# A change to a kernel

A Trainium2 kernel in raw Bass. Each change is traced through the code before it is run; then its result is given, and at the end why.

## The inputs

From the reference program:

~~~python
D_MODEL = 1024
BATCH = 1
SEQ = 512
DEPTH = 1
A_HEADS = 8
A_HEAD_DIM = 128
A_WIDTH = A_HEADS * A_HEAD_DIM
IDX_HEADS = 8
IDX_DIM = 64
TOPK_MAX = 256
Q_BLOCK = 64
B_HEADS = 8
B_KEY_DIM = 128
B_VAL_DIM = 128
B_QK_WIDTH = B_HEADS * B_KEY_DIM
B_V_WIDTH = B_HEADS * B_VAL_DIM
CONV_WIDTH = 4
CHUNK = 64
ROPE_THETA = 500000.0
ROPE_FRACTION = 4
EPS = 1e-6
SPLIT_SIZES = (A_WIDTH, A_WIDTH, A_WIDTH, A_WIDTH,
               IDX_HEADS * IDX_DIM, IDX_DIM, IDX_HEADS,
               B_QK_WIDTH, B_QK_WIDTH, B_V_WIDTH, B_V_WIDTH, B_HEADS, B_HEADS,
               D_MODEL, D_MODEL)
D_IN = 4 * A_WIDTH + IDX_HEADS * IDX_DIM + IDX_DIM + IDX_HEADS + 2 * B_QK_WIDTH + 2 * B_V_WIDTH + 2 * B_HEADS + 2 * D_MODEL
kernel_name = "hybrid_dsa_gdn_gated_merge_block"
_drawn_inputs = setup_inputs
def setup_inputs(seed: int = 0) -> dict:
    key = jax.random.key(seed)
    ks = jax.random.split(key, 20)
    nrm = jax.random.normal
    d = D_MODEL
    conv_ch = 2 * B_QK_WIDTH + B_V_WIDTH
    dt = jnp.exp(jax.random.uniform(ks[10], (DEPTH, B_HEADS), minval=np.log(1e-3), maxval=np.log(1e-1)))
    return {
        "x": nrm(ks[0], (BATCH, SEQ, d), jnp.float32),
        "c": nrm(ks[1], (BATCH, d), jnp.float32),
        "positions": (jnp.arange(SEQ, dtype=jnp.int32)[None, :]
                      + jax.random.randint(ks[2], (BATCH, 1), 0, 1024, dtype=jnp.int32)),
        "w_ada": nrm(ks[3], (DEPTH, d, 3 * d), jnp.float32) * (0.5 * d ** -0.5),
        "b_ada": nrm(ks[4], (DEPTH, 3 * d), jnp.float32) * 0.01,
        "pre_norm_gain": 1.0 + 0.05 * nrm(ks[5], (DEPTH, d), jnp.float32),
        "post_norm_gain": 1.0 + 0.05 * nrm(ks[6], (DEPTH, d), jnp.float32),
        "w_in": nrm(ks[7], (DEPTH, d, D_IN), jnp.float32) * d ** -0.5,
        "idx_k_ln_gain": 1.0 + 0.05 * nrm(ks[8], (DEPTH, IDX_DIM), jnp.float32),
        "idx_k_ln_bias": 0.02 * nrm(ks[9], (DEPTH, IDX_DIM), jnp.float32),
        "dn_conv_w": nrm(ks[11], (DEPTH, CONV_WIDTH, conv_ch), jnp.float32) * CONV_WIDTH ** -0.5,
        "dn_a_log": jnp.log(jax.random.uniform(ks[12], (DEPTH, B_HEADS), minval=1.0, maxval=16.0)),
        "dn_dt_bias": dt + jnp.log(-jnp.expm1(-dt)),
        "dn_norm_gain": 1.0 + 0.05 * nrm(ks[13], (DEPTH, B_VAL_DIM), jnp.float32),
        "w_a_out": nrm(ks[14], (DEPTH, A_WIDTH, d), jnp.float32) * A_WIDTH ** -0.5,
        "w_b_out": nrm(ks[15], (DEPTH, B_V_WIDTH, d), jnp.float32) * B_V_WIDTH ** -0.5,
        "w_o": nrm(ks[16], (DEPTH, d, d), jnp.float32) * d ** -0.5,
    }
def setup_inputs(seed=0):
    import zlib
    import numpy as np
    out = dict(_drawn_inputs(seed))
    spreads = {}
    factors = {'b_ada': 3.62, 'idx_k_ln_gain': 4.176, 'idx_k_ln_bias': 6.978, 'dn_norm_gain': 2.752}
    for name, (base, spread) in spreads.items():
        noise = np.random.default_rng([zlib.crc32(name.encode()), seed]).standard_normal(out[name].shape)
        drawn = base * np.exp(spread * noise) if base else spread * noise
        out[name] = __import__('jax').numpy.asarray(drawn.astype(out[name].dtype))
    for name, factor in factors.items():
        out[name] = (out[name] * factor).astype(out[name].dtype)
    return out
~~~

## The kernel

This version passes the check below. Parts that the changes do not touch are left out, as marked.

~~~python
from contextlib import ExitStack
import numpy as np
import concourse.bass as bass
from concourse import mybir
ALU = mybir.AluOpType
ACT = mybir.ActivationFunctionType
AX_X = mybir.AxisListType.X
F32 = mybir.dt.float32
F32R = mybir.dt.float32r
BF16 = mybir.dt.bfloat16
I32 = mybir.dt.int32
P = 128
D = 1024
S = 512
KT = D // P
NT = S // P
HEADS = 8
HD = 128
IDX_HEADS, IDX_DIM = 8, 64
TOPK = min(256, S // 4)
CONV = 4
# ... lines 22 to 41 left out
R_CONV, R_GAIN, R_BADA, R_C = 0, CONV * 24, CONV * 24 + 8, CONV * 24 + 24
R2_LNG, R2_LNB, R2_NG, R2_ALOG, R2_DT = 0, 1, 2, 8, 16
C_SIGN, C_EYE, C_FREQ = 0, 2, 2 + 16 * 16
# ... lines 45 to 48 left out
GROUPS = 5
# ... lines 50 to 110 left out
    at = C_FREQ
# ... lines 112 to 120 left out
        self.sem, self.steps, self.made = sem, list(steps), 0
        assert len(set(self.steps)) == len(self.steps)
    def at(self, step, h=0):
        return self.sem, h * len(self.steps) + (self.steps.index(step) + 1)
    def inc(self, step):
        assert self.steps[self.made % len(self.steps)] == step, (step, self.steps[self.made % len(self.steps)])
        self.made += 1
        return self.sem, 1
# ... lines 129 to 131 left out
def program(nc, ctx, x, positions, first_cols, w_mod, w_gate, b_gate, post_gain, w_first, w_units, cst_in, cols_in, out):
# ... lines 133 to 146 left out
    pcol = place("pcol", [P, 2, P])
    small_cols = place("small_cols", [P, 64])
# ... lines 149 to 152 left out
    ones_p = place("ones_p", [P, P])
# ... lines 154 to 232 left out
    x_res = place("x_res", [P, NT, D], at=where["h_hi"])
    out_sb = place("out_sb", [P, NT, D], at=where["h_lo"])
    oscr = place("oscr", [P, NT, 2, S], at=where["kraw"])
    x_sb = place("x_sb", [P, NT, D], at=base)
    h_f32 = place("h_f32", [P, 2, S], at=base + NT * D * 4)
    first_hi = place("first_hi", [P, KT, N_FIRST, P], F32R, at=where["L"])
    first_lo = place("first_lo", [P, KT, N_FIRST, P], F32R, at=where["L"] + KT * N_FIRST * P * 4)
    mod_rows = place("mod_rows", [P, GROUPS, KT, 2 * P], at=where["diag"])
    first_raw = place("first_raw", [P, FIRST_RAW, N_FIRST, P], at=where["diag"] + GROUPS * KT * 2 * P * 4)
    x_sq = place("x_sq", [P, D], at=where["w_hi"])
    pos_i = place("pos_i", [P, NT], I32, at=where["w_lo"])
    pos_f = place("pos_f", [P, NT], at=where["w_lo"] + 64)
    rang = place("rang", [P, NT, N_FREQ], at=where["w_lo"] + 128)
    rturn = place("rturn", [P, NT, N_FREQ], at=where["w_lo"] + 512)
    rred = place("rred", [P, 2, NT, N_FREQ], at=where["w_lo"] + 1024)
    rsc = place("rsc", [P, 2, NT, N_FREQ], at=where["w_lo"] + 1024 + ROW)
    rexp = place("rexp", [P, 2, NT, 2 * N_AFREQ + P], at=where["w_lo"] + 1024 + 2 * ROW)
    gc_dram = nc.dram_tensor("gc_rows", (HEADS, S), F32).ap()
    STEP = SUB * P + SUB
    TILE = P // SUB * STEP
    l_dram = nc.dram_tensor("lower_tiles", (HEADS * NT * TILE,), F32).ap()
    inv_dram = nc.dram_tensor("inverse_tiles", (4, 4 * NT * TILE), F32).ap()
    ps = ctx.enter_context(nc.psum_tensor("ps", [P, 8, S], F32))
    def bank(b):
        return ps[:, b, :]
    def tiles(ap):
        return ap.rearrange("p (i f) -> p i f", i=NT)
    def o_row(t):
        return ps[:, 2 * t:2 * t + 2, :].rearrange("p a b -> p (a b)")
    ident, triu, ones = cst[:, C_ID, :], cst[:, C_TRIU, :], cst[:, C_ONES, :]
    def over_tiles(block):
        return cst[:, block:block + 1, :].to_broadcast([P, NT, P])
    G, GC, GL, BETA, EGC, EKD, EGL, NBEGC, HBETA, TMP, NBETA, NGC = range(12)
    SS, RK, RK2, LCOL, VCOL, KCOL, SSQ, EQ = range(8)
    def gh(slot, h, n=P):
        v = gsc[:, slot, :, h:h + 1]
        return v.to_broadcast([P, NT, n]) if n > 1 else v
    def gcol(slot, h, i):
# ... lines 271 to 276 stand in the diff
        return kst[:, slot, h, i:i + 1]
    def per_tile(ap, n=P):
        return ap.unsqueeze(2).to_broadcast([P, NT, n])
    def pcol_at(n, h):
        return pcol[:, 0, n + h:n + h + 1]
    def blk(i):
        return slice(i * P, (i + 1) * P)
    def upper(i):
        return slice(i * P + 64, (i + 1) * P)
    def keys(qt):
        return slice(SO[qt], SO[qt] + (qt + 1) * P)
    def sem(name):
        return ctx.enter_context(nc.semaphore(name))
    def steps(name, names):
        return Steps(sem(name), names)
    s_rows, s_ident, s_cst, s_cols, s_pos, s_bc, s_xres, s_out = (sem(n) for n in (
        "rows_loaded", "identity_loaded", "constants_loaded", "columns_loaded", "positions_loaded", "gate_rows_loaded",
        "residual_loaded", "output_stored"))
    s_x = [sem(f"x_loaded{i}") for i in range(NT)]
    s_mod = [[sem(f"w_ada_loaded{g}_{n}") for n in range(2)] for g in range(GROUPS)]
    s_first = [sem(f"first_weights_loaded{n}") for n in range(FIRST_RAW)]
    s_raw = [sem(f"weights_loaded{s}") for s in range(RING)]
    s_gct, s_zero = sem("decay_rows_stored"), sem("inverse_tiles_zeroed")
    s_low = [sem(f"key_decay_loaded{h}") for h in range(HEADS)]
    s_pb = sem("query_decay_loaded")
    s_turned, s_kodd = sem("index_rows_gathered"), sem("odd_key_rows_loaded")
    s_back = [sem(f"index_rows_returned{n}") for n in range(4)]
    s_lst = [sem(f"lower_stored{h}") for h in range(HEADS)]
    s_blk = [sem("lower_blocks_loaded0"), sem("lower_blocks_loaded1")]
    s_inv = [sem("inverse_stored0"), sem("inverse_stored1")]
    s_pair = [sem("pairs_loaded0"), sem("pairs_loaded1")]
    s_corner = [sem("corners_stored0"), sem("corners_stored1")]
# ... lines 309 to 320 stand in the diff
                     + [a for k in range(KT) for a in [f"lo{k}"] + ([f"wl{k + 2}"] if k + 2 < KT else [])] + ["zero"])
    small_pe = steps("small_pe", ["smT", "gc", "gl", "gcT", "kT"])
    small_act = steps("small_act", ["smT", "tanh", "ab", "na", "ln", "gcT", "egc", "egl", "ekd", "kE", "kO"])
    small_dve = steps("small_dve", ["sm", "z", "az", "beta", "sp1", "sp", "g", "gc", "ngc", "dkd", "nbeta", "hbeta", "nbegc",
                                    "mu", "mus", "cent", "csq", "var", "iw", "kd0", "kd1", "kx", "ksh", "kss", "kcc", "kE"])
    small_pool = steps("small_pool", ["ms", "rstd"])
    iq_act = steps("iq_act", ["q"])
    iq_dve = steps("iq_dve", ["sh", "ss", "ad"])
    iq_pool = steps("iq_pool", ["cc"])
    LOGITS = [(2 * n + b, qt) for n in range(IDX_HEADS // 2) for qt in (1, 2, 3) for b in range(2)]
    logit_pe = steps("logit_pe", [f"l{hd}_{qt}" for hd, qt in LOGITS])
    logit_act = steps("logit_act", [f"r{hd}_{qt}" for hd, qt in LOGITS])
    logit_dve = steps("logit_dve", [f"s{hd}_{qt}" for hd, qt in LOGITS]
                      + [f"{a}{qt}" for qt in (1, 2, 3) for a in ("tril", "fill")] + ["m0"])
    top_dve = steps("top_dve", [f"{a}{t}" for t in (0, 1, 2) for a in ("max", "take")])
    ga_act = steps("ga_act", ["t"])
    key_tap = steps("key_tap", ["tap"])
    key_act = steps("key_act", ["tanh"])
    key_dve = steps("key_dve", ["1", "2", "3"])
    key_sw = steps("key_sw", ["s"])
    low_act = steps("low_act", ["y", "d"])
    gram_pe = steps("gram_pe", ["gram"])
    gram_dve = steps("gram_dve", [f"ss{i}" for i in range(NT)] + ["rk2", "lcol", "L"])
    gram_pool = steps("gram_pool", ["rk", "vcol", "kcol"])
    inv_dve = steps("inv_dve", [f"{a}{i}" for i in range(1, SUB) for a in ("p", "r")])
    inv_act = steps("inv_act", ["T", "U", "X"])
    pair_dve = steps("pair_dve", [f"{a}{n}" for n in range(8) for a in ("p", "r")])
    up_pool = steps("up_pool", ["y", "yup"])
    up_act = steps("up_act", ["E", "d"])
    q_act = steps("q_act", ["tap", "tanh"])
    q_dve = steps("q_dve", ["1", "2", "3", "s"])
    q_pool = steps("q_pool", ["q2", "qe", "eq"])
    v_act = steps("v_act", ["tap", "tanh"])
    v_dve = steps("v_dve", ["1", "2", "3", "s"])
    z_act = steps("z_act", ["tanh"])
    z_dve = steps("z_dve", ["s"])
    solve_pe = steps("solve_pe", ["kT", "Z32", "dU32", "qk", "ssq", "Z64", "T32", "vT", "dU64"])
# ... lines 358 to 379 left out
    norm_dve = steps("norm_dve", [f"{a}{t}" for a in "AB" for t in range(NT)]
                     + [f"{a}{t}" for t in range(NT) for a in ("C", "x0", "x1")])
# ... lines 382 to 404 left out
    def _(sp):
        sp.dma_start(pos_i[:], positions).then_inc(s_pos, 16)
        sp.dma_start(cols[:], cols_in).then_inc(s_cols, 16)
        for i in range(NT):
# ... lines 409 to 411 left out
            elif i == 1:
                sp.dma_start(pcol[:], first_cols).then_inc(s_rows, 16)
        def conditioning(k):
            if k >= GROUPS:
                sp.wait_ge(*pro_pe.at(f"mod{k - GROUPS}"))
            for n in range(2):
                half = slice(n * KT // 2, (n + 1) * KT // 2)
                sp.dma_start(mod_rows[:, k % GROUPS, half, :], w_mod[k, :, half, :]).then_inc(s_mod[k % GROUPS][n], 16)
# ... lines 420 to 458 left out
        def pair_part(ap, h, row, col, rows, n):
            return bass.AP(ap.tensor, ap.offset + h * NT * TILE + row * P + col, [[2 * STEP, 64], [P, rows], [1, n]])
# ... lines 461 to 574 left out
    def _(pe):
        def first_units(k):
            last = k == KT - 1
            pe.wait_ge(*pro_act.at(f"wh{k}"))
            pe.wait_ge(*pro_act.at(f"hi{k}"))
            for q in range(N_FIRST):
                pe.matmul(bank(bank_of(q)), first_hi[:, k, q, :], h_hi[:, k, :], start=(k == 0), stop=False)
            if not last:
                modulation(k + 1)
# ... lines 584 to 594 left out
            for k in ks:
                if k == 0:
                    pe.wait_ge(hi_made, q - N_FIRST + 1)
                    pe.wait_ge(lo_made, q - N_FIRST + 1)
                pe.matmul(out_ap, w_hi[:, slot, k, :], rhs_hi(k), start=(k == 0), stop=False)
                pe.matmul(out_ap, w_hi[:, slot, k, :], rhs_lo(k), start=False, stop=False)
                mm = pe.matmul(out_ap, w_lo[:, slot, k, :], rhs_hi(k), start=False, stop=(k == KT - 1))
                if k == KT - 1:
                    mm.then_inc(unit_done, 1)
        def h_rhs(k):
            return h_hi[:, k, :]
        def hl_rhs(k):
            return h_lo[:, k, :]
        def part(r):
            q, quarter = r // 4 + N_FIRST, r % 4
            kind = UNITS[q][0]
            if quarter == 0 and q >= 2 * PROJ_BANKS:
                take_wait(pe, before_in_bank(q))
            ks = range(2 * quarter, 2 * quarter + 2)
            if kind == "BO":
                if quarter == 0 and UNITS[q][1] == 0:
                    pe.wait_ge(*scan_dve.at("olo", HEADS - 1))
                project(q, lambda k: ob_hi[:, k, :], lambda k: ob_lo[:, k, :], ks)
            elif kind == "AO":
                if UNITS[q][1] == 0:
                    for k in ks:
                        pe.wait_ge(*attend_dve.at("lo", k))
                project(q, lambda k: oa_hi[k][:], lambda k: oa_lo[k][:], ks)
            else:
                project(q, h_rhs, hl_rhs, ks)
        pe.wait_ge(s_ident, 16)
        pe.wait_ge(*pro_dve.at("rowsI"))
        for n in range(2):
            for i in range(NT):
                pe.transpose(ps[0:2 * N_AFREQ, 2 * n, blk(i)], rexp[:, n, i, 0:2 * N_AFREQ], ident)
                mm = pe.transpose(ps[:, 2 * n + 1, blk(i)], rexp[:, n, i, 2 * N_AFREQ:], ident)
        mm.then_inc(*pro_pe.inc("tables"))
        def turn(k):
            if k == 0:
                pe.wait_ge(*pro_dve.at(f"xn{NT - 1}"))
            if k >= 2:
                pe.wait_ge(*pro_act.at(f"h{k - 2}"))
            for i in range(NT):
                mm = pe.transpose(ps[:, 6 + k % 2, blk(i)], x_sb[:, i, blk(k)], ident)
            mm.then_inc(*pro_pe.inc(f"x{k}"))
        def modulation(k):
            if k == 0:
# ... lines 642 to 653 stand in the diff
        def small(r):
            if r == 0:
                pe.wait_ge(*small_act.at("smT"))
                for i in range(NT):
                    mm = pe.transpose(ps[:, 6, i * P:i * P + N_SMALL], smT[0:N_SMALL, blk(i)], ident[0:N_SMALL, 0:N_SMALL])
                mm.then_inc(*small_pe.inc("smT"))
            elif r == R_DECAY:
                pe.wait_ge(s_cst, 16)
                pe.wait_ge(*small_dve.at("g"))
                g_all = gsc[:, G, :, :].rearrange("p i h -> p (i h)")
                pe.matmul(ps[:, 6, 0:NT * HEADS], triu, g_all, start=True, stop=True).then_inc(*small_pe.inc("gc"))
                pe.matmul(ps[:, 6, NT * HEADS:2 * NT * HEADS], ones, g_all, start=True, stop=True).then_inc(
                    *small_pe.inc("gl"))
                for i in range(NT):
                    mm = pe.matmul(ps[0:HEADS, 7, blk(i)], gsc[:, G, i, :], triu, start=True, stop=True)
                mm.then_inc(*small_pe.inc("gcT"))
            elif r == R_IKEY - 2:
                pe.wait_ge(*small_dve.at("kd1"))
                take_wait(pe, PROJ_BANKS)
                for i in range(NT):
                    mm = pe.transpose(ps[:, 3, blk(i)], kdup[:, i, :], ident)
                mm.then_inc(*small_pe.inc("kT"))
        def logits(r):
            for m, (hd, qt) in enumerate(LOGITS):
                if r != R_LOGIT[m]:
                    continue
                if m == 0:
                    pe.wait_ge(s_kodd, 16)
                    pe.wait_ge(*small_dve.at("kx"))
                    pe.wait_ge(*gram_dve.at("L", 3))
                if m % 6 == 0:
                    pe.wait_ge(s_back[m // 6], 2 * 16)
                if m % 2 == 0 and m >= 4:
                    pe.wait_ge(*logit_dve.at("s{}_{}".format(*LOGITS[m - 3])))
                n = (qt + 1) * P
                rows = slice(64 * (hd % 2), 64 * (hd % 2) + 64)
                pe.matmul(ps[:, L_BANK[m % 4], 0:n], iq[rows, hd // 2, blk(qt)], kpad[rows, hd % 2, 0:n], start=True,
# ... lines 691 to 813 left out
        def attend(h, rel):
# ... lines 815 to 846 left out
            elif rel == 8:
                pe.wait_ge(*attend_act.at("Vt", h))
                for kt in range(NT):
                    pe.wait_ge(*attend_act.at(f"pc{kt}", h))
                    mm = pe.matmul(ps[:, 5, kt * P:S], Vt[:, kt, :], probT[:, PO[kt]:PO[kt] + S - kt * P], start=(kt == 0),
                                   stop=(kt == NT - 1), skip_group_check=True)
# ... lines 853 to 886 left out
                pe.wait_ge(*mix_act.at("tb", KT - 1))
                pe.wait_ge(*gate_dve.at("gate1"))
            else:
                order = [(t, k) for t in range(NT) for k in range(KT)]
            for t, k in order:
                if g == 0 and (t, k) == (1, KT - 1):
                    pe.wait_ge(*mix_act.at("yhi", KT - 1))
                    pe.wait_ge(*mix_dve.at("ylo", KT - 1))
                if g == 3 and k == 0:
                    pe.wait_ge(*norm_act.at(f"B{t}"))
                    pe.wait_ge(*norm_dve.at(f"B{t}"))
                o_ap = ps[:, 2 * t + g // 2, (g % 2) * 256:(g % 2) * 256 + 256]
                pe.matmul(o_ap, y_hi[k][:, blk(t)], w_hi[:, pair, k, :], start=(k == 0), stop=False)
                pe.matmul(o_ap, y_hi[k][:, blk(t)], w_lo[:, pair, k, :], start=False, stop=False)
                mm = pe.matmul(o_ap, y_lo[k][:, blk(t)], w_hi[:, pair, k, :], start=False, stop=(k == KT - 1))
                if g > 0 and k == KT - 1:
                    mm.then_inc(*norm_pe.inc(f"{' ABC'[g]}{t}"))
            if g == 0:
                mm.then_inc(unit_done, 2)
    @block.scalar
    def _(act):
        def split(q):
            slot = slot_of(q)
            act.wait_ge(s_raw[slot], ((q - N_FIRST) // RING + 1) * 16)
            if q - RING >= Q_OUT + 2:
                act.wait_ge(*norm_pe.at(f"A{NT - 1}"))
            elif q >= N_FIRST + RING:
                act.wait_ge(unit_done, q - RING + 1)
            act.activation(w_hi[:, slot], raw[:, slot], ACT.Copy).then_inc(hi_made, 1)
        def first_split(k):
            act.wait_ge(s_first[k % FIRST_RAW], (k // FIRST_RAW + 1) * 16)
            act.activation(first_hi[:, k], first_raw[:, k % FIRST_RAW], ACT.Copy).then_inc(*pro_act.inc(f"wh{k}"))
        act.wait_ge(*pro_dve.at("clampc"))
        act.activation(rsc[:], rred[:], ACT.Sin).then_inc(*pro_act.inc("sin"))
        for i in range(NT):
            act.wait_ge(s_x[i], 16)
            if i > 0:
# ... lines 924 to 934 stand in the diff
        act.wait_ge(s_cols, 16)
        for t, (rows, name) in enumerate(((2 * N_AFREQ, "sinA"), (P, "sinI"))):
            act.activation(tab_sin[0:rows, t, :], ps[0:rows, t, :], ACT.Copy,
                           scale=cols[0:rows, C_SIGN + t:C_SIGN + t + 1]).then_inc(*pro_act.inc(name))
        for t, (rows, name) in enumerate(((2 * N_AFREQ, "cosA"), (P, "cosI"))):
            act.activation(tab_cos[0:rows, t, :], ps[0:rows, 2 + t, :], ACT.Copy).then_inc(*pro_act.inc(name))
        first_split(0)
        first_row(1)
        first_split(1)
        for k in range(KT):
            act.wait_ge(*pro_pe.at(f"x{k}"))
            act.wait_ge(*pro_dve.at(f"scale{k}"))
            if k >= 2:
                act.wait_ge(*pro_pool.at(f"lo{k - 2}"))
            act.activation(h_f32[:, k % 2, :], ps[:, 6 + k % 2, :], ACT.Identity, bias=small_cols[:, 8 + k:9 + k],
                           scale=small_cols[:, 24 + k:25 + k]).then_inc(*pro_act.inc(f"h{k}"))
            act.wait_ge(*pro_act.at(f"h{k}"))
            act.activation(h_hi[:, k, :], h_f32[:, k % 2, :], ACT.Copy).then_inc(*pro_act.inc(f"hi{k}"))
            if k + 2 < KT:
                first_row(k + 2)
                first_split(k + 2)
            if k >= 6:
                split(N_FIRST + k - 6)
        def small(r):
            if r == 0:
                unit_ready(act, "S", 0)
                act.activation(smT[0:N_SMALL, :], ps[0:N_SMALL, bank_of(0), :], ACT.Copy).then_inc(*small_act.inc("smT"))
            elif r == 1:
                act.wait_ge(*small_dve.at("sm"))
                act.activation(gsc[:, TMP, :, :], sm[:, :, SM_BETA:SM_BETA + HEADS], ACT.Tanh, scale=0.5).then_inc(
                    *small_act.inc("tanh"))
                act.wait_ge(*small_dve.at("az"))
                act.activation(gsc[:, EGC, :, :], gsc[:, EKD, :, :], ACT.Exp, scale=-1.0).then_inc(*small_act.inc("ab"))
                act.wait_ge(s_rows, 16)
                act.activation(small_cols[:, 48:56], pcol[:, 1, R2_ALOG:R2_ALOG + HEADS], ACT.Exp).then_inc(*small_act.inc("na"))
            elif r == R_SOFT:
                act.wait_ge(*small_dve.at("sp1"))
                act.activation(gsc[:, EGC, :, :], gsc[:, EGC, :, :], ACT.Ln).then_inc(*small_act.inc("ln"))
            elif r == R_DECAY:
                act.wait_ge(*small_pe.at("gcT"))
                act.activation(gcT[:], ps[0:HEADS, 7, :], ACT.Copy).then_inc(*small_act.inc("gcT"))
# ... lines 976 to 979 left out
            elif r == R_IKEY:
                act.wait_ge(*small_dve.at("kx"))
                act.activation(kpad[0:64, 0, :], kx[0:64, :], ACT.Copy).then_inc(*small_act.inc("kE"))
                act.activation(kpad[64:P, 1, :], kx[64:P, :], ACT.Copy).then_inc(*small_act.inc("kO"))
        def index_rows(r):
            for n in range(4):
                if r == ends_at("I", n):
                    unit_ready(act, "I", n)
                    act.activation(iq[:, n, :], bank(unit_bank("I", n)), ACT.Copy).then_inc(*iq_act.inc("q"))
            for m, (hd, qt) in enumerate(LOGITS):
# ... lines 990 to 993 left out
                act.activation(ps[:, L_BANK[m % 4], 0:n], ps[:, L_BANK[m % 4], 0:n], ACT.Relu, scale=IDX_DIM ** -0.5).then_inc(
                    *logit_act.inc(f"r{hd}_{qt}"))
        def merge_gate(n):
            unit_ready(act, "GA", n)
            act.activation(th[:, n, :], bank(unit_bank("GA", n)), ACT.Tanh, scale=0.5).then_inc(*ga_act.inc("t"))
        def key(h, r):
            if r == R_TAP[h]:
                unit_ready(act, "K", h)
                act.activation(kraw[:, h, :], bank(unit_bank("K", h)), ACT.Copy, scale=pcol_at(R_CONV + 3 * 24 + 8, h)).then_inc(
                    *key_tap.inc("tap"))
            elif r == R_KEY[h] + 2:
# ... lines 1005 to 1009 left out
                act.activation(tz[:, 1, :], kraw[:, h, :], ACT.Tanh, scale=0.5).then_inc(*key_act.inc("tanh"))
        def low_decay(h):
            act.wait_ge(s_low[h], 16)
            act.wait_ge(*small_dve.at("ngc"))
            for i in range(NT):
                ins = act.activation(L[:, h, i, :], L[:, h, i, :], ACT.Relu, bias=gcol(NGC, h, i))
            ins.then_inc(*low_act.inc("y"))
            act.wait_ge(*low_act.at("y", h))
            act.activation(L[:, h], L[:, h], ACT.Exp, scale=-1.0).then_inc(*low_act.inc("d"))
# ... lines 1019 to 1023 left out
        def rows(h, rel):
            if rel == 4:
# ... lines 1026 to 1031 left out
                act.activation(yq[:], bank(unit_bank("Q", h)), ACT.Copy, scale=pcol_at(R_CONV + 3 * 24, h)).then_inc(
                    *q_act.inc("tap"))
            elif rel == 6:
# ... lines 1035 to 1037 left out
                act.activation(tz[:, 0, :], yq[:], ACT.Tanh, scale=0.5).then_inc(*q_act.inc("tanh"))
            elif rel == 8:
# ... lines 1040 to 1042 left out
                act.activation(yv[:], bank(unit_bank("V", h)), ACT.Copy, scale=pcol_at(R_CONV + 3 * 24 + 16, h)).then_inc(
                    *v_act.inc("tap"))
            elif rel == 10:
                act.wait_ge(*v_dve.at("3", h))
                act.wait_ge(*q_dve.at("s", h))
                act.activation(tz[:, 0, :], yv[:], ACT.Tanh, scale=0.5).then_inc(*v_act.inc("tanh"))
            elif rel == 12:
# ... lines 1050 to 1053 left out
                act.activation(tz[:, 1, :], bank(unit_bank("Z", h)), ACT.Tanh, scale=0.5).then_inc(*z_act.inc("tanh"))
        def solve(h, rel):
            if rel == 0:
# ... lines 1057 to 1059 left out
                for i in range(NT):
                    ins = act.activation(kd[:, h % 2, i, :], ps[:, 5, blk(i)], ACT.Copy, scale=gcol(EKD, h, i))
                ins.then_inc(*solve_act.inc("kd"))
            elif rel == 10:
                act.wait_ge(*solve_pe.at("ssq", h))
                act.activation(kst[:, SSQ, h, :], ps[:, 5, 0:NT], ACT.Copy).then_inc(*solve_act.inc("ssq"))
            elif rel == 11:
                act.wait_ge(*solve_pe.at("T32", h))
                act.activation(T[:], tiles(bank(4)), ACT.Copy).then_inc(*solve_act.inc("T32"))
            elif rel == 13:
# ... lines 1070 to 1073 left out
                for i in range(NT):
                    ins = act.activation(vb[:, i, :], ps[:, 5, blk(i)], ACT.Copy, scale=kcol(VCOL, h, i))
                ins.then_inc(*solve_act.inc("vb"))
        def scan(h, rel):
            if rel in (17, 20, 23, 26):
                i = (rel - 17) // 3
                act.wait_ge(*scan_pe.at(f"O{i}", h))
                act.activation(o_tok[:, i, :], ps[:, 6, P:2 * P], ACT.Copy).then_inc(*scan_act.inc(f"o{i}"))
                if i == NT - 1:
# ... lines 1083 to 1085 left out
                    for t in range(NT):
                        ins = act.activation(junk[:, t, :], o_tok[:, t, :], ACT.Square, scale=HD ** -0.5,
                                             accum_out=fo[:, h, 0, t:t + 1])
                    ins.then_inc(*scan_act.inc("so"))
            elif rel == 28:
                act.wait_ge(*scan_pool.at("f", h))
                for t in range(NT):
                    ins = act.activation(o_tok[:, t, :], o_tok[:, t, :], ACT.Copy, scale=fo[:, h, 1, t:t + 1])
                ins.then_inc(*scan_act.inc("on"))
            elif rel == 30:
                act.wait_ge(*scan_dve.at("og", h))
                act.activation(ob_hi[:, h, :], obt[:], ACT.Copy).then_inc(*scan_act.inc("ohi"))
        def attention_rows(h, r):
            if r == ends_at("AQ", h):
# ... lines 1100 to 1107 left out
                act.activation(qk2[h % 2][:, 0, :], bank(unit_bank("AQ", h)), ACT.Copy).then_inc(*aq_act.inc("c"))
            if r == ends_at("AK", h):
                unit_ready(act, "AK", h)
                act.activation(qk2[h % 2][:, 1, :], bank(unit_bank("AK", h)), ACT.Copy).then_inc(*ak_act.inc("c"))
            if r == ends_at("AV", h):
# ... lines 1113 to 1119 left out
                act.activation(vT[h][:], bank(unit_bank("AV", h)), ACT.Copy).then_inc(*av_act.inc("c"))
            if r == ends_at("AZ", h):
# ... lines 1122 to 1128 left out
                act.activation(za[h][:], bank(unit_bank("AZ", h)), ACT.Tanh, scale=0.5).then_inc(*az_act.inc("c"))
        SB = (3, 4, 6, 7)
        def attend(h, rel):
            if rel == 0:
# ... lines 1133 to 1135 left out
                act.activation(Vt[:].rearrange("p i f -> p (i f)"), bank(5), ACT.Copy).then_inc(*attend_act.inc("Vt"))
            elif rel == 3:
                act.wait_ge(*attend_dve.at("nb", h))
                for qt in range(NT):
                    act.activation(prob[:, keys(qt)], prob[:, keys(qt)], ACT.Exp, bias=amx[:, 1, qt:qt + 1],
                                   scale=HD ** -0.5, accum_out=amx[:, 2, qt:qt + 1]).then_inc(*attend_act.inc(f"e{qt}"))
            elif rel in (6, 7):
                for kt in (0, 1) if rel == 6 else (2, 3):
# ... lines 1144 to 1146 left out
                    act.activation(probT[:, PO[kt]:PO[kt] + S - kt * P], ps[:, SB[kt], kt * P:S], ACT.Copy).then_inc(
                        *attend_act.inc(f"pc{kt}"))
            elif rel == 9:
# ... lines 1150 to 1152 left out
                act.activation(oa_hi[h][:], oat[:], ACT.Copy).then_inc(*attend_act.inc("hi"))
        def mix(m, r):
            if r == ends_at("GB", m):
# ... lines 1156 to 1160 left out
                act.activation(th_b[:], bank(unit_bank("GB", m)), ACT.Tanh, scale=0.5).then_inc(*mix_act.inc("tb"))
            if r == ends_at("AO", m):
# ... lines 1163 to 1165 left out
                act.activation(y_hi[m][:], ysum[0][:], ACT.Copy, scale=0.5).then_inc(*mix_act.inc("yhi"))
        def inverse(b, rel):
            if rel == -4:
# ... lines 1169 to 1171 left out
                act.activation(binv[:, 1], cols[:, C_EYE:C_EYE + SUB * SUB].rearrange("p (i j) -> p i j", i=SUB), ACT.Copy).then_inc(
                    *inv_act.inc("T"))
            elif rel == len(INV_ROWS[b]):
                act.wait_ge(*inv_dve.at(f"r{SUB - 1}", b))
                act.activation(binv[:, 2], binv[:, 1].rearrange("p i j -> p j i"), ACT.Copy).then_inc(*inv_act.inc("U"))
        def corners(b):
# ... lines 1178 to 1180 left out
            act.activation(pair_xt[:], pair_x[:].rearrange("p i c -> p c i"), ACT.Copy).then_inc(*inv_act.inc("X"))
# ... lines 1182 to 1212 left out
        for n, part in enumerate("ABC"):
            for t in range(NT):
                act.wait_ge(*norm_pe.at(f"{part}{t}"))
                at = oscr[:, t, :, :].rearrange("p a b -> p (a b)")[:, O_COLS[part]]
                act.activation(at, o_row(t)[:, O_COLS[part]], ACT.Square, scale=1.0 / 32.0,
                               accum_out=small_cols[:, 4 * n + t:4 * n + t + 1]).then_inc(*norm_act.inc(f"{part}{t}"))
    @block.gpsimd
    def _(pool):
# ... lines 1221 to 1231 left out
        pool.memset(ones_p[:], 1.0).then_inc(*pro_pool.inc("ones"))
        pool.wait_ge(*pro_pool.at("half"))
        for i in range(NT):
            pool.wait_ge(*pro_act.at(f"ssq{i}"))
            pool.tensor_scalar(small_cols[:, 4 + i:5 + i], small_cols[:, i:i + 1], 1.0 / D, EPS, ALU.mult, ALU.add).then_inc(
                *pro_pool.inc(f"ms{i}"))
            pool.wait_ge(*pro_pool.at(f"ms{i}"))
            pool.tensor_tensor(small_cols[:, 4 + i:5 + i], small_cols[:, 4 + i:5 + i], nhalf[:, 0:1], ALU.pow).then_inc(
                *pro_pool.inc(f"rstd{i}"))
        def first_split(k):
            pool.wait_ge(*pro_act.at(f"wh{k}"))
# ... lines 1243 to 1246 left out
        for k in range(KT):
            pool.wait_ge(*pro_act.at(f"hi{k}"))
# ... lines 1249 to 1254 left out
        pool.wait_ge(*pro_pe.at(f"mod{KT - 1}"))
        pool.memset(zero[:], 0.0).then_inc(*pro_pool.inc("zero"))
        def small(r):
            if r == R_LN:
                pool.wait_ge(*small_dve.at("var"))
                pool.tensor_scalar(small_cols[:, 40:44], small_cols[:, 36:40], 1.0 / IDX_DIM, EPS, ALU.mult, ALU.add).then_inc(
                    *small_pool.inc("ms"))
                pool.wait_ge(*small_pool.at("ms"))
                pool.tensor_tensor(small_cols[:, 40:44], small_cols[:, 40:44], nhalf[:, 0:4], ALU.pow).then_inc(
# ... lines 1264 to 1323 left out
        for t in range(NT):
            acc = small_cols[:, 16 + t:17 + t]
            pool.wait_ge(*norm_act.at(f"B{t}"))
            pool.tensor_tensor(acc, small_cols[:, t:t + 1], small_cols[:, 4 + t:5 + t], ALU.add).then_inc(
                *norm_pool.inc(f"AB{t}"))
            pool.wait_ge(*norm_pool.at(f"AB{t}"))
            pool.tensor_scalar(acc, acc, EPS, None, ALU.add).then_inc(*norm_pool.inc(f"eps{t}"))
        for t in range(NT):
            acc = small_cols[:, 16 + t:17 + t]
            pool.wait_ge(*norm_act.at(f"C{t}"))
            pool.wait_ge(*norm_pool.at(f"eps{t}"))
            pool.tensor_tensor(acc, acc, small_cols[:, 8 + t:9 + t], ALU.add).then_inc(*norm_pool.inc(f"ms{t}"))
            pool.wait_ge(*norm_pool.at(f"ms{t}"))
            pool.tensor_tensor(acc, acc, nhalf[:, 0:1], ALU.pow).then_inc(*norm_pool.inc(f"rs{t}"))
    @block.vector
    def _(dve):
        dve.wait_ge(s_pos, 16)
        dve.tensor_copy(pos_f[:], pos_i[:]).then_inc(*pro_dve.inc("posf"))
        dve.wait_ge(*pro_dve.at("posf"))
        dve.wait_ge(s_cols, 16)
        r, rc = rred[:, 0], rred[:, 1]
        dve.tensor_tensor(rang[:], pos_f[:].unsqueeze(2).to_broadcast([P, NT, N_FREQ]),
                          cols[:, C_FREQ:C_FREQ + N_FREQ].unsqueeze(1).to_broadcast([P, NT, N_FREQ]), ALU.mult).then_inc(
            *pro_dve.inc("ang"))
        dve.wait_ge(*pro_dve.at("ang"))
        magic = 1.5 * 2.0 ** 23
        dve.tensor_scalar(rturn[:], rang[:], 1.0 / (2 * np.pi), magic, ALU.mult, ALU.add).then_inc(*pro_dve.inc("turns"))
        dve.wait_ge(*pro_dve.at("turns"))
        dve.tensor_scalar(rturn[:], rturn[:], magic, None, ALU.subtract).then_inc(*pro_dve.inc("whole"))
        c1 = 6.28125
        c2 = float(np.float32(np.round((2 * np.pi - c1) * 2.0 ** 22) / 2.0 ** 22))
        c3 = float(np.float32(2 * np.pi - c1 - c2))
        dve.wait_ge(*pro_dve.at("whole"))
        dve.scalar_tensor_tensor(out=r, in0=rturn[:], scalar=-c1, in1=rang[:], op0=ALU.mult, op1=ALU.add).then_inc(
            *pro_dve.inc("r1"))
        for n, cc in ((2, c2), (3, c3)):
            dve.wait_ge(*pro_dve.at(f"r{n - 1}"))
            dve.scalar_tensor_tensor(out=r, in0=rturn[:], scalar=-cc, in1=r, op0=ALU.mult, op1=ALU.add).then_inc(
                *pro_dve.inc(f"r{n}"))
        dve.wait_ge(*pro_dve.at("r3"))
        dve.tensor_scalar(rc, r, np.pi / 2, None, ALU.add).then_inc(*pro_dve.inc("rc"))
        dve.wait_ge(*pro_dve.at("rc"))
        dve.tensor_scalar(rturn[:], rc, np.pi, -2 * np.pi, ALU.is_gt, ALU.mult).then_inc(*pro_dve.inc("wrap"))
        dve.wait_ge(*pro_dve.at("wrap"))
        dve.tensor_tensor(rc, rc, rturn[:], ALU.add).then_inc(*pro_dve.inc("rc2"))
        pi = float(np.nextafter(np.float32(np.pi), np.float32(0)))
        dve.tensor_scalar(r, r, -pi, pi, ALU.max, ALU.min).then_inc(*pro_dve.inc("clamp"))
        dve.wait_ge(*pro_dve.at("rc2"))
        dve.tensor_scalar(rc, rc, -pi, pi, ALU.max, ALU.min).then_inc(*pro_dve.inc("clampc"))
        dve.wait_ge(s_rows, 16)
        dve.tensor_scalar(small_cols[:, 16:24], pcol[:, 0, R_BADA + 8:R_BADA + 16], 1.0, None, ALU.add).then_inc(
            *pro_dve.inc("bias1"))
        dve.tensor_scalar(small_cols[:, 44:45], pcol[:, 1, R2_NG:R2_NG + 1], 0.5, None, ALU.mult).then_inc(
            *pro_dve.inc("hgain"))
        dve.wait_ge(*pro_act.at("sin"))
        made, packed_sc = rexp[:].rearrange("p a i f -> p (a i) f"), rsc[:].rearrange("p a i f -> p (a i) f")
        for name, at, count, n in (("rowsA", 0, N_AFREQ, 2), ("rowsI", N_AFREQ, N_IFREQ, P // N_IFREQ)):
            dve.tensor_copy(made[:, :, 2 * at:2 * at + n * count].rearrange("p b (m f) -> p b m f", m=n),
                            packed_sc[:, :, at:at + count].unsqueeze(2).to_broadcast([P, 2 * NT, n, count])).then_inc(
                *pro_dve.inc(name))
        def scale_rows(i):
            dve.wait_ge(*pro_pool.at(f"rstd{i}"))
            dve.tensor_scalar(x_sb[:, i, :], x_sb[:, i, :], small_cols[:, 4 + i:5 + i], None, ALU.mult).then_inc(
                *pro_dve.inc(f"xn{i}"))
# ... lines 1388 to 1400 stand in the diff
            dve.wait_ge(*pro_pe.at(f"mod{k}"))
            dve.tensor_tensor(small_cols[:, 8 + k:9 + k], ps[:, 4 + k % 2, 2 * P:2 * P + 1], pcol[:, 0, R_BADA + k:R_BADA + k + 1],
                              ALU.add).then_inc(*pro_dve.inc(f"shift{k}"))
            dve.scalar_tensor_tensor(out=small_cols[:, 24 + k:25 + k], in0=ps[:, 4 + k % 2, 2 * P + 1:2 * P + 2],
                                     scalar=small_cols[:, 16 + k:17 + k], in1=pcol[:, 0, R_GAIN + k:R_GAIN + k + 1], op0=ALU.add,
# ... lines 1406 to 1414 stand in the diff
            mod_columns(k)
            if k + 1 < KT:
                mod_sum(k + 1, range(3, KT))
        swap_all = [i // 16 * 16 + (i + 8) % 16 for i in range(32)]
        swap_idx = [(i + 8) % 16 if i < 16 else i for i in range(32)]
        def small(r):
            if r == 0:
                dve.wait_ge(*small_pe.at("smT"))
                dve.tensor_copy(sm[:], tiles(bank(6))[:, :, 0:N_SMALL]).then_inc(*small_dve.inc("sm"))
                dve.wait_ge(*small_dve.at("sm"))
                dve.tensor_tensor(gsc[:, G, :, :], sm[:, :, SM_DECAY:SM_DECAY + HEADS],
                                  pcol[:, 1, R2_DT:R2_DT + HEADS].unsqueeze(1).to_broadcast([P, NT, HEADS]), ALU.add).then_inc(
                    *small_dve.inc("z"))
                dve.wait_ge(*small_dve.at("z"))
                dve.scalar_tensor_tensor(out=gsc[:, EKD, :, :], in0=gsc[:, G, :, :], scalar=-1.0, in1=gsc[:, G, :, :],
                                         op0=ALU.mult, op1=ALU.max).then_inc(*small_dve.inc("az"))
            elif r == 1:
                dve.wait_ge(*small_act.at("tanh"))
                dve.tensor_scalar(gsc[:, BETA, :, :], gsc[:, TMP, :, :], 0.5, 0.5, ALU.mult, ALU.add).then_inc(
                    *small_dve.inc("beta"))
                dve.wait_ge(*small_act.at("ab"))
                dve.tensor_scalar(gsc[:, EGC, :, :], gsc[:, EGC, :, :], 1.0, None, ALU.add).then_inc(*small_dve.inc("sp1"))
            elif r == R_SOFT:
                dve.wait_ge(*small_act.at("ln"))
                dve.scalar_tensor_tensor(out=gsc[:, G, :, :], in0=gsc[:, G, :, :], scalar=0.0, in1=gsc[:, EGC, :, :],
                                         op0=ALU.max, op1=ALU.add).then_inc(*small_dve.inc("sp"))
                dve.wait_ge(*small_dve.at("sp"))
                dve.wait_ge(*small_act.at("na"))
                dve.scalar_tensor_tensor(out=gsc[:, G, :, :], in0=gsc[:, G, :, :], scalar=-1.0,
                                         in1=small_cols[:, 48:56].unsqueeze(1).to_broadcast([P, NT, HEADS]), op0=ALU.mult,
                                         op1=ALU.mult).then_inc(*small_dve.inc("g"))
            elif r == R_DECAY:
                dve.wait_ge(s_cst, 16)
                dve.wait_ge(*small_pe.at("gl"))
                dve.tensor_copy(gsc[:, GC:GL + 1, :, :].rearrange("p a i h -> p (a i h)"), ps[:, 6, 0:2 * NT * HEADS]).then_inc(
                    *small_dve.inc("gc"))
                dve.wait_ge(*small_dve.at("gc"))
# ... lines 1452 to 1462 left out
            elif r == R_LN:
                dve.tensor_reduce(small_cols[:, 32:36], sm[:, :, 0:IDX_DIM], AX_X, ALU.add).then_inc(*small_dve.inc("mu"))
                dve.wait_ge(*small_dve.at("mu"))
                dve.tensor_scalar(small_cols[:, 32:36], small_cols[:, 32:36], 1.0 / IDX_DIM, None, ALU.mult).then_inc(
                    *small_dve.inc("mus"))
                dve.wait_ge(*small_dve.at("mus"))
                dve.tensor_tensor(cent[:], sm[:, :, 0:IDX_DIM], per_tile(small_cols[:, 32:36], IDX_DIM),
# ... lines 1470 to 1473 left out
                dve.tensor_reduce(small_cols[:, 36:40], csq[:], AX_X, ALU.add).then_inc(*small_dve.inc("var"))
                dve.tensor_scalar(sm[:, :, SM_IW:SM_IW + IDX_HEADS], sm[:, :, SM_IW:SM_IW + IDX_HEADS], IDX_HEADS ** -0.5,
                                  None, ALU.mult).then_inc(*small_dve.inc("iw"))
            elif r == R_LN + 2:
                dve.wait_ge(*small_pool.at("rstd"))
                for n in range(2):
                    dve.tensor_tensor(kdup[:, :, n * IDX_DIM:(n + 1) * IDX_DIM], cent[:],
                                      per_tile(small_cols[:, 40:44], IDX_DIM), ALU.mult).then_inc(*small_dve.inc(f"kd{n}"))
            elif r == R_IKEY:
                dve.wait_ge(*small_pe.at("kT"))
                dve.tensor_scalar(kx[:], bank(3), pcol[:, 1, R2_LNG:R2_LNG + 1], pcol[:, 1, R2_LNB:R2_LNB + 1], ALU.mult,
# ... lines 1485 to 1636 left out
        def scan(h, rel):
# ... lines 1638 to 1656 left out
            elif rel == 29:
# ... lines 1658 to 1660 left out
                dve.scalar_tensor_tensor(out=obt[:], in0=bank(7), scalar=small_cols[:, 44:45], in1=zb[:, h % 2, :],
# ... lines 1662 to 1737 left out
        def gate_rows(r):
            for k in range(KT):
                if r == R_MIX[1] + 6 * k + 4:
                    dve.wait_ge(s_gada[k % 2], (k // 2 + 1) * 16)
                    w = pcol[:, 0, R_C + k:R_C + k + 1]
# ... lines 1743 to 1798 left out
        for t in range(NT):
            gated("C", t)
            dve.wait_ge(*norm_pool.at(f"rs{t}"))
            for n in range(2):
# ... lines 1803 to 1805 left out
                dve.scalar_tensor_tensor(out=out_sb[:, t, half], in0=out_sb[:, t, half], scalar=small_cols[:, 16 + t:17 + t],
# ... lines 1807 to 1816 left out
    elif kind in FIRST_COL:
# ... lines 1818 to 1823 left out
def laid_out(a):
# ... lines 1825 to 1828 left out
    cols[:, 0, R_BADA:R_BADA + 16] = b_ada[0:2 * D].reshape(2 * KT, P).T
    cols[:, 0, R_C:R_C + 8] = a["c"].reshape(KT, P).T
# ... lines 1831 to 1860 left out
~~~

## The check

Each version is built for the chip and then run in the instruction-level simulator with its race detector on. The run must end, and the outputs must be finite and agree with the reference within bounds. A version can fail by a data race, a semaphore race, a deadlock, NaN or inf, wrong values, a read of memory that it has not written, or a refusal by the build. The simulator fills memory that was never written with NaN and refuses most reads of bytes that still belong to an earlier tile.

## Change 1, to the kernel above

~~~diff
--- before.py
+++ after.py
@@ -271,6 +271,9 @@
         return gsc[:, slot, i, h:h + 1]
     def gvec(slot, h):
         return gsc[:, slot, :, h]
+    MOD_DIRECT = KT // 2
+    def first_mod(k):
+        return MOD_DIRECT if k == 0 else 0
     L_BANK = [6, 7, 3, 4]
     GRAM_BANK = [5, 6, 7, 4, 5, 5, 5, 5]
     def kcol(slot, h, i):
@@ -309,12 +312,12 @@
     s_T, s_U = sem("T_loaded"), [sem("U_loaded0"), sem("U_loaded1")]
     s_gada = [sem("gate_weights_loaded0"), sem("gate_weights_loaded1")]
     hi_made, lo_made, unit_done = sem("hi_made"), sem("lo_made"), sem("unit_done")
-    pro_pe = steps("pro_pe", ["tables", "x0", "x1", "mod0"]
+    pro_pe = steps("pro_pe", ["tables", "direct", "x0", "mod0", "x1"]
                    + [a for k in range(KT) for a in ([f"mod{k + 1}"] if k + 1 < KT else []) + ([f"x{k + 2}"] if k + 2 < KT else [])])
     pro_act = steps("pro_act", ["sin", "ssq0", "ssq1", "ssq2", "ssq3", "row0", "sinA", "sinI", "cosA", "cosI", "wh0", "row1", "wh1"]
                     + [a for k in range(KT) for a in [f"h{k}", f"hi{k}"] + ([f"row{k + 2}", f"wh{k + 2}"] if k + 2 < KT else [])])
     pro_dve = steps("pro_dve", ["posf", "ang", "turns", "whole", "r1", "r2", "r3", "rc", "wrap", "rc2", "clamp", "clampc", "bias1", "hgain", "rowsA", "rowsI"]
-                    + ["xn0", "xn1", "xn2"] + [f"row{j}_0" for j in range(1, 4)] + ["xn3"] + [f"row{j}_0" for j in range(4, KT)]
+                    + ["xn0", "xn1", "xn2"] + [f"row{j}_0" for j in (5,)] + ["xn3"] + [f"row{j}_0" for j in (6, 7)]
                     + [a for k in range(KT) for a in ([f"row{j}_{k + 1}" for j in (1, 2)] if k + 1 < KT else [])
                        + [f"shift{k}", f"scale{k}"] + ([f"row{j}_{k + 1}" for j in range(3, KT)] if k + 1 < KT else [])])
     pro_pool = steps("pro_pool", ["half", "ones"] + [f"{a}{i}" for i in range(NT) for a in ("ms", "rstd")] + ["wl0", "wl1"]
@@ -642,12 +645,21 @@
                 pe.wait_ge(*pro_pool.at("ones"))
             pe.wait_ge(*pro_dve.at(f"row{KT - 1}_{k}"))
             for n in range(2):
-                mm = pe.matmul(ps[:, 4 + k % 2, 2 * P + n:2 * P + n + 1], mod_rows[:, k % GROUPS, 0, n * P:(n + 1) * P], ones_p[:, 0:1],
-                               start=True, stop=True)
+                mm = pe.matmul(ps[:, 4 + k % 2, 2 * P + n:2 * P + n + 1], mod_rows[:, k % GROUPS, first_mod(k), n * P:(n + 1) * P],
+                               ones_p[:, 0:1], start=(k > 0), stop=True, skip_group_check=True)
             mm.then_inc(*pro_pe.inc(f"mod{k}"))
+        def first_modulation():
+            pe.wait_ge(s_mod[0][0], 16)
+            pe.wait_ge(s_rows, 16)
+            for j in range(MOD_DIRECT):
+                for n in range(2):
+                    mm = pe.matmul(ps[:, 4, 2 * P + n:2 * P + n + 1], mod_rows[:, 0, j, n * P:(n + 1) * P],
+                                   pcol[:, 0, R_C + j:R_C + j + 1], start=(j == 0), stop=False, skip_group_check=True)
+            mm.then_inc(*pro_pe.inc("direct"))
+        first_modulation()
         turn(0)
+        modulation(0)
         turn(1)
-        modulation(0)
         pe.wait_ge(*pro_act.at("cosI"))
         for k in range(KT):
             first_units(k)
@@ -924,11 +936,11 @@
                 act.wait_ge(*pro_act.at(f"ssq{i - 1}"))
             act.activation(x_sq[:], x_sb[:, i, :], ACT.Square, accum_out=small_cols[:, i:i + 1]).then_inc(*pro_act.inc(f"ssq{i}"))
         def first_row(k):
-            act.wait_ge(s_mod[k % GROUPS][0], (k // GROUPS + 1) * 16)
+            act.wait_ge(s_mod[k % GROUPS][first_mod(k) // (KT // 2)], (k // GROUPS + 1) * 16)
             if k >= 2:
                 act.wait_ge(*pro_dve.at(f"scale{k - 2}"))
-            act.activation(ps[:, 4 + k % 2, 0:2 * P], mod_rows[:, k % GROUPS, 0, :], ACT.Copy,
-                           scale=pcol[:, 0, R_C:R_C + 1]).then_inc(*pro_act.inc(f"row{k}"))
+            act.activation(ps[:, 4 + k % 2, 0:2 * P], mod_rows[:, k % GROUPS, first_mod(k), :], ACT.Copy,
+                           scale=pcol[:, 0, R_C + first_mod(k):R_C + first_mod(k) + 1]).then_inc(*pro_act.inc(f"row{k}"))
         act.wait_ge(s_rows, 16)
         first_row(0)
         act.wait_ge(*pro_pe.at("tables"))
@@ -1388,13 +1400,13 @@
         def mod_sum(k, js):
             acc = ps[:, 4 + k % 2, 0:2 * P]
             for j in js:
-                if j == KT // 2:
+                if j == KT // 2 or (k == 0 and j == MOD_DIRECT + 1):
                     dve.wait_ge(s_mod[k % GROUPS][1], (k // GROUPS + 1) * 16)
-                if j == 1:
+                if j == first_mod(k) + 1:
                     dve.wait_ge(*pro_act.at(f"row{k}"))
                 else:
                     dve.wait_ge(*pro_dve.at(f"row{j - 1}_{k}"))
-                total = mod_rows[:, k % GROUPS, 0, :] if j == KT - 1 else acc
+                total = mod_rows[:, k % GROUPS, first_mod(k), :] if j == KT - 1 else acc
                 dve.scalar_tensor_tensor(out=total, in0=mod_rows[:, k % GROUPS, j, :], scalar=pcol[:, 0, R_C + j:R_C + j + 1],
                                          in1=acc, op0=ALU.mult, op1=ALU.add).then_inc(*pro_dve.inc(f"row{j}_{k}"))
         def mod_columns(k):
@@ -1406,9 +1418,9 @@
                                      op1=ALU.mult).then_inc(*pro_dve.inc(f"scale{k}"))
         for i in range(3):
             scale_rows(i)
-        mod_sum(0, range(1, 4))
+        mod_sum(0, (5,))
         scale_rows(3)
-        mod_sum(0, range(4, KT))
+        mod_sum(0, (6, 7))
         for k in range(KT):
             if k + 1 < KT:
                 mod_sum(k + 1, (1, 2))
~~~

### Trace

1. The diff, hunk by hunk.
   - `MOD_DIRECT = KT // 2` = 4; `first_mod(0)` = 4, otherwise 0.
   - `pro_pe` gains "direct" and puts "mod0" before "x1". `pro_dve` drops row1_0 to row4_0.
   - `modulation(k)`: the lhsT block becomes `first_mod(k)`, `start=(k > 0)`. New `first_modulation()` runs 8 matmuls into bank 4, columns 256 and 257.
   - ACT `first_row`: semaphore half, `mod_rows` block and `pcol` column follow `first_mod(k)`.
   - DVE `mod_sum`: the wait on the second half, the wait on the row and the total's block move; k=0 runs j = 5, then 6 and 7.

2. Do the step lists match the issue order? On PE: tables, `first_modulation` (direct), `turn(0)` (x0), `modulation(0)` (mod0), `turn(1)` (x1). The list begins "tables", "direct", "x0", "mod0", "x1". On DVE: xn0, xn1, xn2, row5_0, xn3, row6_0, row7_0; the list gives the same. For k=1, `mod_sum(1, (1, 2))` and `mod_sum(1, range(3, KT))` surround shift0 and scale0 as before. The assertion in `inc` holds. A search for row1_0 to row4_0: at k=0, j=5 equals `first_mod(0) + 1` and waits on row0, j=6 waits on row5_0, j=7 on row6_0. No removed name is asked for.

3. Does the new PE order deadlock? `turn(0)` waits for xn3. `modulation(0)` waits for ones and row7_0. DVE reaches row7_0 through row0 from ACT, s_mod[0][1], and the rstd steps. ACT issues row0 after the ssq steps and needs only s_mod[0][1] and s_rows; `scale{k-2}` is asked for only when k >= 2. None of these needs mod0 or x1. `first_modulation` waits only on loads. No cycle.

4. Are the loaded bytes there? `conditioning(0)` loads blocks 0 to 3 into s_mod[0][0] and 4 to 7 into s_mod[0][1]. The direct matmuls read blocks 0 to 3 after s_mod[0][0] >= 16. ACT reads block 4 after `s_mod[0][4 // 4]` = s_mod[0][1]. DVE at j=5 has `(k == 0 and j == MOD_DIRECT + 1)` and waits on s_mod[0][1]. `pcol` columns R_C + j are 120 + j, with R_C = 96 + 24, so 120 to 127 of 128, after s_rows. Reads closed.

5. Is block 4 overwritten while still being read? At j=7 the total goes to `mod_rows[:, 0, 4, :]`. ACT's read of block 4 is row0; row5_0 waits for it, and row6_0 and row7_0 chain on that. PE reads block 4 after row7_0. Blocks 0 to 3 are read by direct alone. The slot is reloaded by `conditioning(5)`, which waits for mod0; TensorE matmuls complete in program order, so direct is finished too. Slot reuse closes.

6. Are the direct operands legal and of the right meaning? lhsT is [128, 128] fp32 from SBUF, rhs [128, 1] fp32, output [128, 1] fp32 in bank 4. Output m is the sum over p of `mod_rows[p, 0, j, n*128 + m] * c[p]`, the product the vector path formed before the ones column summed it. The arithmetic is equivalent if all four j terms accumulate.

7. Do they accumulate? Run the loop on bank 4:
   - j=0, n=0: `start=(j == 0)` is true. The bank's written-bits clear, column 256 gets A0, bit 256 is set.
   - j=0, n=1: `start` is true again. The Trainium skill's PSUM page says such a matmul clears the bits of the whole 2 KiB bank in the quadrants written, whichever bytes it writes. All 128 partitions are written, so bit 256 clears; its data A0 stays. Column 257 gets B0, bit 257 is set.
   - j=1, n=0: start is false and bit 256 is clear, so column 256 is overwritten with A1. A0 is lost.
   - j=1, n=1: bit 257 is set, giving B0 + B1.
   - j=2, j=3: column 256 is A1+A2+A3, column 257 is B0+B1+B2+B3.
   `modulation(0)` has start false for both columns and both bits set, so it adds the rest: column 256 holds blocks 1 to 7, column 257 all eight. `skip_group_check=True` drops a check; it does not restore a bit.

8. Does anything set bit 256 between the two j=0 matmuls, or mend the sum later? They are adjacent on PE. ACT and DVE writes to PSUM do not change the bits. `mod_columns(0)` reads `2 * P` into small_cols column 8 as shift0, adding only the bias. Nothing restores A0.

9. How large is the loss? w_ada is drawn with scale 0.5/32 and c with 1, so a shift has deviation about 0.5 and one missing block of eight about 0.5 * sqrt(1/8) = 0.18. It enters as bias on the 128 channels of h block 0 for all 512 tokens, against entries of h near 1. Over the whole of h that is roughly 6 percent in norm, feeding all projections and the top-k choice. The value stays finite.

10. Is bank 4 shared without order? `first_row(0)` on ACT writes bank 4 columns 0 to 255 after s_mod[0][1] and s_rows; DVE accumulates there afterwards. Direct writes columns 256 and 257 after s_mod[0][0] and s_rows. ACT waits for "tables" only after row0, and no printed line waits for "direct". The bytes are disjoint, but the same page says TensorE and ScalarE or VectorE on one bank and quadrant at once collide. The guards `norm_act.at(f"B{t}")` before g == 3 show the kernel ordering such pairs elsewhere. Here the overlap depends on load timing: the second half loads later and ACT has four squares first, so the short direct group may finish before. The exposure is real and stays open.

11. Later trips: for k >= 1, `start=(k > 0)` is true with single-shot groups, block 0 and s_mod half 0, as earlier. The second start clears the bits of the whole bank, column 256's among them, but nothing adds to that column's sum before `mod_columns(k)` reads it.

12. Weighing. The lost A0 happens on every schedule and changes shift0 by far more than rounding. The unordered sharing of bank 4 by PE with ACT and DVE is a second fault, which would stop the run earlier if the accesses coincide or the detector demands order by bank. The certain fault ranks first, so the forecast is finite but wrong output, with a bank conflict as the main alternative.

Verdict before the run: it gives wrong values (chance of passing: 4 in 100).

### Result

The version failed with a data race.

~~~text
PsumBankConflict: PSUM bank conflict (core 0): Activation WRITE(ps) and the earlier PE WRITE(ps) both use PSUM bank 4, partitions 0-31, and nothing orders them: the earlier instruction is PE instruction #24 and engine Activation is only synchronized with PE instructions through #0.
Prior Instruction I-689 :  PE Matmult out=[dt.float32@ps_set+2305:[[4096, 128], [1, 1]]] in=[dt.float32@pcol_51_set+123:[[256, 128], [1, 1]], dt.float32@mod_rows_183_set+896:[[10240, 128], [1, 128]]] start_tensor_calc=False stop_tensor_calc=False tile_size=(128, 128) tile_position=(0, 0)  update:S[pro_pe]++1
Current Instruction I-5138 : ACT Activation wait:S[w_ada_loaded0_1]>=16 out=[dt.float32@ps_set+2048:[[4096, 128], [1, 256]]] in=[dt.float32@mod_rows_183_set+1024:[[10240, 128], [1, 256]], 0, dt.float32@pcol_51_set+124:[[256, 128], [1, 1]], 0] func=ActivationFunctionType.Copy  update:S[pro_act]++1
~~~

## Trying a fix

Step 10 found it: PE #24 (I-689) is the last direct matmul, column 257 at ps+2305; ACT I-5138, `row0`, writes bank 4 from ps+2048 with no wait for "direct". Step 7's repeated `start` remains behind it. ACT needs that wait; only the first matmul may start.

~~~diff
--- before.py
+++ after.py
@@ -655,5 +655,5 @@
                 for n in range(2):
                     mm = pe.matmul(ps[:, 4, 2 * P + n:2 * P + n + 1], mod_rows[:, 0, j, n * P:(n + 1) * P],
-                                   pcol[:, 0, R_C + j:R_C + j + 1], start=(j == 0), stop=False, skip_group_check=True)
+                                   pcol[:, 0, R_C + j:R_C + j + 1], start=(j == 0 and n == 0), stop=False, skip_group_check=True)
             mm.then_inc(*pro_pe.inc("direct"))
         first_modulation()
@@ -943,4 +943,5 @@
                            scale=pcol[:, 0, R_C + first_mod(k):R_C + first_mod(k) + 1]).then_inc(*pro_act.inc(f"row{k}"))
         act.wait_ge(s_rows, 16)
+        act.wait_ge(*pro_pe.at("direct"))
         first_row(0)
         act.wait_ge(*pro_pe.at("tables"))
~~~

`row0` now follows all eight direct matmuls, and DVE's bank 4 work follows `row0`. Column 257 starts on a cleared bit and overwrites, while column 256 keeps its bit, so both hold all eight blocks after `modulation(0)`. PE needs `rowsI`, which needs only ACT's earlier `sin`, so the wait closes no cycle. No step count changes. What remains is a left-out line that relied on the old order of "x1" and "mod0". Chance of passing: 90 in 100.

The patched version passed the check.

The pass bears out the missing order: with ACT waiting for "direct", no PSUM bank conflict is reported, and no values fail; the patched version was not run on a chip. The patch cures the fault: the missing order between row0 and the direct matmuls in bank 4, which it supplies, was the fault itself. The `start` hunk had no run of its own.

## Why change 1 failed

The rule comes from the message and the Trainium skill's PSUM page: two engines on one bank and quadrant must be ordered, even at disjoint columns. A chip would be harmed whenever the accesses coincide: a collision error and mostly dropped ACT writes. In the original kernel, bank 4's first printed PE write was `mod0`, after `row7_0` and so after row0.

The trace in hindsight. Step 10 found the exact pair, then weakened it: "the short direct group may finish before". Likely load timing is not an order, and the step itself had noted that no printed line waits for "direct". Step 12 then ranked the lost A0 first because it "happens on every schedule". But wrong values are judged only once the run has ended, while the race detector objects to the missing order itself, and the check's list names a data race as a way to fail. Row0 is also issued long before the outputs are compared.

Steps 7 and 8 hold by the PSUM page: the second `start` clears the bit of column 256, so A0 is overwritten. That result was never seen, since the conflict stopped the version before any comparison. The patched version does not have this fault: with `start=(j == 0 and n == 0)` the bank's bits are cleared once, before either column holds a sum.

To carry over. When a matmul is added or moved into a PSUM bank that ScalarE or VectorE also uses, find the wait that orders each pair of engines by bank and quadrant; disjoint columns and likely load timing do not count. Rank a missing order ahead of wrong values, which are compared only after the run ends.
